# A change to a kernel

A Trainium2 kernel in raw Bass for eight cores. Each change is traced through the code before it is run; then its result is given, and at the end why.

## The inputs

From the reference program:

~~~python
D_MODEL = 2048
BATCH = 1
SEQ = 1024
DEPTH = 1
CHUNK = 64
N_MEM = 256
EPS = 1e-6
A_HEADS = 16
A_KV_HEADS = 2
A_HEAD_DIM = 64
WINDOW = 128
WINDOW_CHUNKS = WINDOW // CHUNK
A_WIDTH = A_HEADS * A_HEAD_DIM
B_HEADS = 4
B_HEAD_DIM = 128
B_WIDTH = B_HEADS * B_HEAD_DIM
IDX_HEADS = 4
IDX_DIM = 64
TOPK_MAX = 256
Q_BLOCK = 128
C_HEADS = 4
C_HEAD_DIM = 128
C_WIDTH = C_HEADS * C_HEAD_DIM
MIX_WIDTH = A_WIDTH + B_WIDTH + C_WIDTH
N_BUCKETS = 32
MAX_DISTANCE = 1024
N_BIAS_HEADS = A_HEADS + B_HEADS
SPLIT_SIZES = (A_WIDTH, A_KV_HEADS * A_HEAD_DIM, A_KV_HEADS * A_HEAD_DIM,
               B_WIDTH, B_WIDTH, B_WIDTH,
               IDX_HEADS * IDX_DIM, IDX_DIM, IDX_HEADS,
               C_WIDTH, MIX_WIDTH)
IN_WIDTH = sum(SPLIT_SIZES)
kernel_name = "hybrid_chunk_causal_swa_dsa_memory_block"
_drawn_inputs = setup_inputs
def setup_inputs(seed: int = 0) -> dict:
    key = jax.random.key(seed)
    ks = jax.random.split(key, 10)
    f32 = jnp.float32
    x = jax.random.normal(ks[0], (BATCH, SEQ, D_MODEL), f32)
    mem = jax.random.normal(ks[1], (BATCH, N_MEM, D_MODEL), f32)
    g_norm = 1.0 + 0.01 * jax.random.normal(ks[2], (DEPTH, D_MODEL), f32)
    w_in = jax.random.normal(ks[3], (DEPTH, D_MODEL, IN_WIDTH), f32) * D_MODEL ** -0.5
    sinks = jax.random.normal(ks[4], (DEPTH, A_HEADS), f32)
    rel_bias = 0.5 * jax.random.normal(ks[5], (N_BUCKETS, N_BIAS_HEADS), f32)
    g_mem = 1.0 + 0.01 * jax.random.normal(ks[6], (DEPTH, D_MODEL), f32)
    w_mem_kv = jax.random.normal(ks[7], (DEPTH, D_MODEL, 2 * C_WIDTH), f32) * D_MODEL ** -0.5
    w_out = jax.random.normal(ks[8], (DEPTH, MIX_WIDTH, D_MODEL), f32) * MIX_WIDTH ** -0.5
    g_final = 1.0 + 0.01 * jax.random.normal(ks[9], (D_MODEL,), f32)
    return {"x": x, "mem": mem, "g_norm": g_norm, "w_in": w_in, "sinks": sinks,
            "rel_bias": rel_bias, "g_mem": g_mem, "w_mem_kv": w_mem_kv,
            "w_out": w_out, "g_final": g_final}
def setup_inputs(seed=0):
    import zlib
    import numpy as np
    out = dict(_drawn_inputs(seed))
    spreads = {}
    factors = {'g_norm': 8.0, 'sinks': 8.0, 'g_mem': 8.0, 'g_final': 5.571}
    for name, (base, spread) in spreads.items():
        noise = np.random.default_rng([zlib.crc32(name.encode()), seed]).standard_normal(out[name].shape)
        drawn = base * np.exp(spread * noise) if base else spread * noise
        out[name] = __import__('jax').numpy.asarray(drawn.astype(out[name].dtype))
    for name, factor in factors.items():
        out[name] = (out[name] * factor).astype(out[name].dtype)
    return out
~~~

## The kernel

This version passes the check below. Parts that the changes do not touch are left out, as marked.

~~~python
import math
from contextlib import ExitStack
import concourse.bass as bass
from concourse import mybir
F32 = mybir.dt.float32
F32R = mybir.dt.float32r
BF16 = mybir.dt.bfloat16
F16 = mybir.dt.float16
I32 = mybir.dt.int32
ALU = mybir.AluOpType
ACT = mybir.ActivationFunctionType
AX = mybir.AxisListType
P = 128
CORES = 8
SEQ, D = 1024, 2048
KT = D // P
NB = SEQ // P
NMEM = 256
EPS = 1e-6
CHUNK = 64
NCHUNK = SEQ // CHUNK
TOPK = 256
ROUNDS = 32
NBUCKET, MAXDIST = 32, 1024
AH, BH, CH, IH = 16, 4, 4, 4
PAIRS = AH // 2
A_SCALE = 64 ** -0.5
BC_SCALE = 128 ** -0.5
IDX_SCALE = 64 ** -0.5
IW_SCALE = IH ** -0.5
MASKED = -3.0e38
BARRED = -1.0e38
C_AQ, C_AK, C_AV = 0, 1024, 1152
C_BQ, C_BK, C_BV = 1280, 1792, 2304
C_IQ, C_IK, C_IW = 2816, 3072, 3136
C_CQ, C_GATE = 3140, 3652
IQW = IH * CHUNK + IH
QW = IQW + 256 + 512
FIXED, FREE = 5, 3
SLOTS = 1 + FIXED + FREE
SLOT_PLACE = [0] + list(range(NB))
SLOT_COLS = SLOTS * P
GROUPS = [(0, P), (P, P * (1 + FIXED))] + [(P * (1 + FIXED + i), P * (2 + FIXED + i)) for i in range(FREE)]
def halves(core):
    low = [i <= core // 2 for i in range(1, FREE + 1)]
    blocks = list(range(FIXED)) + [i if low[i - 1] else FIXED + i - 1 - core // 2 for i in range(1, FREE + 1)]
    return low, blocks
OWN_TILES = 3 * KT + KT // 2
S_EARLY, S_INDEX = 6, 8
GROUP = [5, 5, 6, 5, 5, 6, 8, 8]
GROUP_END = [sum(GROUP[:g + 1]) for g in range(len(GROUP))]
T_A = [(m, half) for half in range(2) for m in range(PAIRS)]
T_C = [(m, half) for half in range(2) for m in range(12, 16)]
T_B = [(m, half) for half in range(2) for m in range(8, 12)]
T_ORDER = T_A + T_C + T_B
T_BETWEEN = 4
# ... lines 57 to 86 left out
PLAN = plan()
AT = {entry: n for n, entry in enumerate(PLAN)}
ENTRIES = len(PLAN)
NRAW, NW, NX, NXW, NRING, NMT = 5, 4, 3, 4, 12, 4
NSQ = 5
WARM = 10
WW = 1032
LOOK = 6
def tile_width(kind):
    return {"Q": QW, "IK": KT * CHUNK, "q": 512}.get(kind, 1024)
def has_tile(kind, i):
    return kind in ("Q", "q", "O", "MK", "U", "V", "T") or (kind == "IK" and i == 0)
TILES = [n for n, (kind, i) in enumerate(PLAN) if has_tile(kind, i)]
TILE = {n: t for t, n in enumerate(TILES)}
KIND = [PLAN[n][0] for n in TILES]
SPLIT = [kind not in ("q", "V") for kind in KIND]
IN_RING = [SPLIT[t] and KIND[t] != "IK" for t in range(len(TILES))]
LAST_USE = [n + 1 if PLAN[n][0] == "MK" else n for n in TILES]
RING_TILES = [t for t in range(len(TILES)) if IN_RING[t]]
RING = {t: r for r, t in enumerate(RING_TILES)}
SPLITS = [0]
for _t in range(len(TILES)):
    SPLITS.append(SPLITS[-1] + SPLIT[_t])
SPLIT_TILES = [t for t in range(len(TILES)) if SPLIT[t]]
def split_step(t):
    if KIND[t] == "IK":
        return AT["Q", KT - 3]
    r = RING[t]
    if r < NW - 1:
        return -1
    free = 0 if r < NW else LAST_USE[RING_TILES[r - NW]] + 1
    return max(free, TILES[t] - LOOK)
SPLIT_AT = {}
# ... lines 120 to 123 left out
CHOOSE_BESIDE = {0: (4,), 5: (1, 2, 4), 6: (1, 3, 5), 8: (1, 3, 5, 7)}
CHOOSE_AT = []
# ... lines 126 to 128 left out
BY_POOL = [KIND[t] == "O" and (split_step(t) in CHOOSE_AT or PLAN[split_step(t)][0] == "q" and split_step(t) > AT["O", 4])
           for t in range(len(TILES))]
AHEAD_AT = AT["S", S_EARLY - 2]
AHEAD = [TILE[AT["O", i]] for i in range(NRAW)]
POOL_LOWS, DVE_LOWS = [0], [0]
# ... lines 134 to 136 left out
TILE_FROM, W_TILES, X_TILES = {}, 0, 0
# ... lines 138 to 144 left out
M0, T0 = AT["MK", 0], AT["T", 0]
A_L_AT = [M0 + 4 * j for j in range(PAIRS)]
A_T_AT = [n + 3 for n in A_L_AT]
A_V_AT = [n + 5 for n in A_L_AT]
A_Y_AT = [n + 7 for n in A_L_AT]
C_L_AT = [T0 + 1, T0 + 4]
C_T_AT = [T0 + 4, T0 + 7]
C_V_AT = [T0 + 6, T0 + 11]
C_Y_AT = [T0 + 8, T0 + 13]
B_S_AT = [T0 + 2, T0 + 5]
B_P_AT = [T0 + 10, T0 + 11, T0 + 12, T0 + 13, T0 + 14]
CQ_AT = M0 + 1
KZ_AT, AQ_AT = AT["O", 52], AT["O", 54]
SCORE_AT = [AT["q", S_EARLY + 1], AT["S", S_EARLY], AT["q", S_EARLY + 2], AT["S", S_EARLY + 1]]
SUMS_AT = AT["q", S_INDEX]
TURN_AT = [AT["O", 0], AT["O", 1]]
W_AT = AT["O", 2]
CHOSEN_AT = [M0 + 2 + 2 * i for i in range(8)]
STEP_DONE = [6 + 3 * r for r in range(ROUNDS)]
NARROWED = STEP_DONE[-1]
CONSTS = 96
MASK_MOVE_AT = AT["MK", 10]
BIAS_AT = AT["MV", 12]
PIECES = 2 * (NMEM // P)
PIECE = D // 2
PIECE_AT = [AT["O", i] for i in (2, 8, 14, 20)]
PIECE_WAIT = 5
MEM_RSTD_AT = AT["O", 28]
MEM_TURN_AT = AT["O", 36]
TA_BUILD_AT, TB_BUILD_AT = AT["q", S_INDEX], AT["S", S_INDEX - 1]
TA_AT = [AT["O", i] for i in (18, 22, 26, 30)]
TA_MASK_AT = [n + 6 for n in TA_AT]
TB_AT = AT["O", 36]
GATE_AT = [AT["O", 33], AT["O", 49]]
SILU_AT = [AT["O", 36], AT["O", 50]]
PAIR_END = [AT["O", KT * (p + 1) - 1] + 1 for p in range(3)] + [M0]
KST_AT = AT["O", 12]
RES_AT = [AT["T", 7], AT["T", 9]]
GF_AT = [AT["U", 4], AT["U", 6]]
RECS_AT = AT["U", 2]
ST_AT = AT["O", GROUP_END[-1]]
ST_ACT = (4, 5, 8)
QUERY_AFTER_MEM = 15
B_EXP_AT, B_SUM_AT = B_S_AT[1] + 2, B_S_AT[1] + 4
B_Y_AT = AT["T", len(T_A) + len(T_C) - 1]
U_PLACES = ((0, 1, 2, 3), (4, 5, 6, 7))
LINE_AT = [AT["Q", 4], AT["Q", 12]]
BQ_AT, IQ_AT, OWN_SCALED_AT = AT["q", 0], AT["IK", 3], AT["IK", 0]
BQ_COPY_AT, IQ_COPY_AT = AT["IK", 1], AT["IK", 2]
V_ASK = {AT["U", 2 * p + 5]: p for p in range(6)}
V_ASK.update({AT["T", len(T_A) + T_BETWEEN + p - 6]: p for p in (6, 7)})
X_LEAD = 3
LINE_STORE_AT = AT["IK", 3]
LINE_L, LINE_H, LINE_F, LINE_A = 0, 192, 896, 1472
LINE = 1792
A_ROW, B_ROW, B_ROWS_AT, QB = LINE - LINE_A, 1536, 16 * (LINE - LINE_A), 4
LINE_STORES, TABLE_BUILDS = 1 + BH, 1 + len(GROUPS)
END_HALF = [AT["T", T_ORDER.index((11, half))] for half in range(2)]
FINAL = [(0, 512, 4), (512, 1024, 5), (1024, 1536, 2), (1536, 1792, 3), (1792, 2048, 3)]
EARLY = 2
FINAL_AT = [END_HALF[0] + 1, END_HALF[0] + 2]
class Semaphores:
    def __init__(self, sem):
# ... lines 208 to 254 left out
        self.q_low = sem("q_low")
        self.ikT_act = sem("ikT_act")
        self.ikT_dve = sem("ikT_dve")
        self.idx_ready = sem("idx_ready")
        self.relu_ready = sem("relu_ready")
        self.idx_added = sem("idx_added")
        self.w_scaled = sem("w_scaled")
        self.w_masked = sem("w_masked")
        self.narrowed = sem("narrowed")
        self.sel_done = sem("sel_done")
        self.mask_moved = sem("mask_moved")
        self.mask_max = sem("mask_max")
        self.tbm_ready = sem("tbm_ready")
        self.own_evac = sem("own_evac")
        self.gate_tanh = sem("gate_tanh")
        self.sg_ready = sem("sg_ready")
        self.st_evA = sem("st_evA")
        self.st_evD = sem("st_evD")
        self.zeroed = sem("zeroed")
# ... lines 274 to 277 left out
        self.aq_turned = sem("aq_turned")
# ... lines 279 to 345 left out
def turned_at(m):
    return m + 1 if m < 8 else m - 3 if m >= 12 else m + 5
def y_bank_cols(m):
    a = P * (m - 8) if 8 <= m < 12 else 256 + P * (m % 2)
    return slice(a, a + P)
def hybrid_layer(nc, xT, xwT, x_rows, x_own, memT, mem_rows, gains, w_stream, sinks, rel_bias, one_hot, picks_in, free_in, g_final,
                 mask_b, mask_a, out):
    ctx = ExitStack()
    with ctx:
        line_dram = nc.dram_tensor("line_dram", (B_ROWS_AT + BH * QB * B_ROW,), F32, kind="Internal").ap()
        ta_dram = nc.dram_tensor("ta_dram", (AH, CHUNK, 256), F32, kind="Internal").ap()
        tb_dram = nc.dram_tensor("tb_dram", (BH * QB, CHUNK // QB, SLOT_COLS), F32, kind="Internal").ap()
        KB = 1024
        end = [(nc.sbuf_base + 31) // 32 * 32]
        def at(name, shape, dt, offset):
            return nc.alloc_sbuf_tensor_at(name, shape, dt, offset=offset)
        def take(nbytes):
            end[0] += nbytes
            return end[0] - nbytes
        WH, WL = take(NW * 4 * WW), take(NW * 4 * WW)
# ... lines 366 to 368 left out
        NATIVE = take(4 * KB)
        wk_raw = at("wk_raw", [P, 2, 512], F32, NATIVE)
        wv_even = at("wv_even", [P, 1024], F32, NATIVE)
        OWN_HI, OWN_LO = take(8 * KB), take(8 * KB)
# ... lines 373 to 376 left out
        RH, RL = take(NRING * 4 * KB), take(NRING * 4 * KB)
# ... lines 378 to 393 left out
        TB = at("TB", [P, 2, SLOT_COLS], F32, RH + 16 * KB)
# ... lines 395 to 402 left out
        TA = at("TA", [P, AH, 256], F32, RL + 16 * KB)
        SB = at("SB", [P, 2, SLOT_COLS], F32, RL + 16 * KB)
        UT = at("UT", [P, 2, 2, 512], F32, RL + 25 * KB)
        ST = at("ST", [P, SLOTS, 256], F32, RL + 32 * KB)
        SA = at("SA", [P, 2, 2, 257], F32, RL + 41 * KB)
        y = at("y", [P, 4, P], F32, RL + 41 * KB + 4128)
        A = take(9 * KB)
# ... lines 410 to 412 left out
        PT = at("PT", [P, 2, 512], F32, A)
        cqT = at("cqT", [P, CH, P], F32, A + 4 * KB)
        B = take(12 * KB)
# ... lines 416 to 423 left out
        C = take(8 * KB)
# ... lines 425 to 429 left out
        XS = take(4 * KB)
# ... lines 431 to 434 left out
        F = take(8 * KB)
# ... lines 436 to 440 left out
        upto = at("upto", [P, SEQ], F16, F + 2 * KB)
        msk = at("msk", [P, SLOT_COLS], F32, F)
        swapped = at("swapped", [P, FREE * P], F32, F + 4608)
        bqT = at("bqT", [P, BH, P], F32, take(2 * KB))
        iqT = at("iqT", [P, IH, P], F32, take(2 * KB))
        W = at("W", [P, SEQ], F32, take(4 * KB))
# ... lines 447 to 449 left out
        def small(name, n, dt=F32, parts=P):
            return at(name, [parts, n], dt, take((4 * n + 31) // 32 * 32))
# ... lines 452 to 465 left out
        count, quota, facing, cut, short = (picked[:, i:i + 1] for i in range(5))
# ... lines 467 to 476 left out
        banks = [ctx.enter_context(nc.psum_tensor(f"bank{i}", [P, n, 512], F32)) for i, n in enumerate((3, 2, 1, 2))]
# ... lines 478 to 480 left out
        s = Semaphores(lambda n: ctx.enter_context(nc.semaphore(n)))
        block = ctx.enter_context(nc.Block())
        def raw_of(t, a, z):
            return w_raw[:, SPLITS[t] % NRAW, a:z]
        def loaded(t):
            i = PLAN[TILES[t]][1]
            if KIND[t] == "q":
                return s.n_loaded[i % 2], 16 * (i // 2 + 1)
            if KIND[t] == "V":
                return s.n_loaded[i % 2], 16 * (KT // 2 + i // 2 + 1)
            return s.w_loaded[SPLITS[t] % NRAW], 16 * (SPLITS[t] // NRAW + 1)
        def ring_of(t):
            return RING[t] % NW
        def chunks(t, n):
            return t.rearrange("p (c k) -> p c k", c=n)
        def by_half(t, side):
            return t.rearrange("p (j s q) -> p j s q", j=4, s=2)[:, :, side, :]
        def keys_of(k, place):
            return [t[:, k % NRING, P * place:P * place + P] for t in (hn_hi, hn_lo)]
        @block.sync
        def _(sp):
            def tile(t):
# ... lines 503 to 508 left out
                if KIND[t] == "q":
                    k = PLAN[TILES[t]][1]
                    if k >= 2:
                        sp.wait_ge(s.w_used, AT["q", k - 2] + 1)
                    sp.dma_start(wk_raw[:, k % 2, :], src).then_inc(sem, 16)
                elif KIND[t] == "V":
                    p = PLAN[TILES[t]][1]
# ... lines 516 to 519 left out
                    else:
                        sp.wait_ge(s.cq_turned, 1)
                        sp.wait_ge(s.sq_done, PIECES)
                    sp.dma_start((wv_even, wv_odd)[p % 2][:, :], src).then_inc(sem, 16)
                else:
                    if SPLITS[t] >= NRAW:
# ... lines 526 to 528 left out
                        else:
                            sp.wait_ge(s.w_low_dve, DVE_LOWS[gone + 1])
                    sp.dma_start(raw_of(t, 0, w), src).then_inc(sem, 16)
            def xw_tile(k):
                if k >= NXW:
                    sp.wait_ge(s.xw_low, 2 * (k - NXW) + 2)
                    sp.wait_ge(s.wsq_done, k - NXW + 1)
                sp.dma_start(xw_raw[:, k % NXW, :], xwT[k]).then_inc(s.xw_loaded[k % NXW], 16)
            def x_tile(k):
                if k >= NX:
                    sp.wait_ge(s.x_low, k - NX + 1)
                    sp.wait_ge(s.xsq_done, k - NX + 1)
                sp.dma_start(x_raw[:, k % NX, :], xT[k]).then_inc(s.x_loaded[k % NX], 16)
            def along_line(first, *steps):
                return bass.AP(line_dram.tensor, line_dram.offset + first, [list(step) for step in steps])
            for n, (kind, i) in enumerate(PLAN):
# ... lines 545 to 581 left out
                if n in TA_AT:
# ... lines 583 to 587 left out
                    for rows, cols, first in ((slice(0, CHUNK), slice(0, 256), 0), (slice(CHUNK, P), slice(0, P), 0),
                                              (slice(CHUNK, P), slice(P, 256), CHUNK)):
                        src = ta_dram[heads, :, first:first + cols.stop - cols.start].rearrange("h p k -> p h k")
                        sp.dma_start(TA[rows, heads, cols], src).then_inc(s.ta_loaded[c], 16)
                if n == TB_AT:
                    for hp in range(2):
                        src = tb_dram[2 * QB * hp:2 * QB * hp + 2 * QB].rearrange("r q k -> (r q) k")
                        sp.dma_start(TB[:, hp, :], src).then_inc(s.tb_loaded, 16)
                if kind == "MK":
                    if i == 0:
                        sp.wait_ge(s.w_used, AT["S", 11] + 1)
                    if i >= NMT:
                        sp.wait_ge(s.memT_low, i - NMT + 1)
                    sp.dma_start(memT_raw[:, i % NMT, :], memT[i]).then_inc(s.memT_loaded[i % NMT], 16)
                if n == MASK_MOVE_AT:
                    sp.wait_ge(s.sel_done, 2)
                    sp.wait_ge(s.sg_ready, 2)
                    sp.wait_ge(s.aq_turned, 2)
                    L, H = slice(0, CHUNK), slice(CHUNK, P)
                    for dst, src in ((msk[L, 0:P], W[L, 0:P]), (msk[H, 0:P], W[L, 0:P]),
                                     (msk[L, P:P * (1 + FIXED)], W[H, 0:P * FIXED]), (msk[H, P:P * (1 + FIXED)], W[H, 0:P * FIXED]),
                                     (swapped[L, :], W[H, P * FIXED:SEQ]), (swapped[H, :], W[L, P * FIXED:SEQ])):
                        sp.dma_start(dst, src).then_inc(s.mask_moved, 16)
                if n in RES_AT:
                    c = RES_AT.index(n)
                    if c == 0:
                        sp.wait_ge(s.w_used, AT["MV", KT - 1] + 1)
                    cols = slice(1024 * c, 1024 * c + 1024)
                    sp.dma_start(h_res[:, cols], x_own[:, cols]).then_inc(s.xres_loaded, 16)
                if n in GF_AT:
                    c = GF_AT.index(n)
                    if c == 0:
# ... lines 620 to 635 left out
        def _(pool):
# ... lines 637 to 641 left out
            def low(t):
                pool.wait_ge(s.w_high, SPLITS[t + 1])
                pool.wait_ge(s.w_low_dve, DVE_LOWS[t])
                w = tile_width(KIND[t])
                pool.tensor_tensor(w_lo[:, ring_of(t), 0:w], raw_of(t, 0, w), w_hi[:, ring_of(t), 0:w].bitcast(F32), ALU.subtract)\
                    .then_inc(s.w_low, 1)
            for n in range(ENTRIES):
# ... lines 649 to 658 left out
                if n == BIAS_AT:
                    pool.wait_ge(s.mask_max, 1)
                    pool.wait_ge(s.tb_loaded, 32)
                    for hp in range(2):
                        pool.tensor_tensor(TB[:, hp, :], TB[:, hp, :], msk[:, :], ALU.add).then_inc(s.tbm_ready, 1)
        @block.scalar
        def _(act):
            def xw_high(k):
                act.wait_ge(s.xw_loaded[k % NXW], 16 * (k // NXW) + 16)
                g = gT[:, k:k + 1]
                act.activation(own_hi[:, k, :], xw_raw[:, k % NXW, 0:P], ACT.Copy, scale=g).then_inc(s.xw_high, 1)
                act.activation(win_hi[:, k, :], xw_raw[:, k % NXW, P:384], ACT.Copy, scale=g).then_inc(s.xw_high, 1)
            def xw_square(k):
                if k >= NSQ:
                    act.wait_ge(s.w_used, AT["Q", k - NSQ] + 1)
                act.activation(wsq[:, k % NSQ, :], xw_raw[:, k % NXW, :], ACT.Square).then_inc(s.wsq_done, 1)
            def x_high(k):
                act.wait_ge(s.x_loaded[k % NX], 16 * (k // NX) + 16)
                if k == 6:
                    act.wait_ge(s.line_done, 2)
                if k == 8:
                    act.wait_ge(s.w_used, AT["Q", KT - 1] + 1)
                if k == 11:
                    act.wait_ge(s.q_turned, 1)
                    act.wait_ge(s.iq_turned, 1)
                if k >= NRING:
                    act.wait_ge(s.w_used, AT["S", k - NRING] + 1)
                act.activation(hn_hi[:, k % NRING, :], x_raw[:, k % NX, :], ACT.Copy, scale=gT[:, k:k + 1]).then_inc(s.x_high, 1)
            def x_square(k):
                if k >= 3:
                    act.wait_ge(s.xsq_added, k - 2)
                dst = xsq_sum[:, :] if k == 0 else xsq[:, k % 2, :]
                act.activation(dst, x_raw[:, k % NX, :], ACT.Square).then_inc(s.xsq_done, 1)
            def high(t):
                act.wait_ge(*loaded(t))
                w = tile_width(KIND[t])
                if KIND[t] == "IK":
                    act.activation(ikw[:, :, 0, :], chunks(raw_of(t, 0, w), KT), ACT.Copy).then_inc(s.w_high, 1)
                    return
                if RING[t] >= NW:
                    act.wait_ge(s.w_used, LAST_USE[RING_TILES[RING[t] - NW]] + 1)
                act.activation(w_hi[:, ring_of(t), 0:w], raw_of(t, 0, w), ACT.Copy).then_inc(s.w_high, 1)
            def mem_high(k):
                act.wait_ge(s.memT_loaded[k % NMT], 16 * (k // NMT) + 16)
                if k >= NMT:
                    act.wait_ge(s.w_used, AT["MV", k - NMT] + 1)
                act.activation(memT_hi[:, k % NMT, :], memT_raw[:, k % NMT, :], ACT.Copy, scale=gT[:, KT + k:KT + k + 1])\
                   .then_inc(s.memT_high, 1)
            def split(n):
                for t in SPLIT_AT.get(n, []):
                    high(t)
                    if KIND[t] == "MK":
                        mem_high(PLAN[TILES[t]][1])
            def q_high(k):
                act.wait_ge(s.w_used, AT["q", k] + 1)
                if k == 0:
                    act.wait_ge(s.xw_low, 2 * KT)
                if k >= 2:
                    act.wait_ge(s.w_used, AT["S", k - 2] + 1)
                act.activation(q_hi[:, k % 2, :], bank[5], ACT.Copy).then_inc(s.q_high, 1)
            def y_high(m):
                act.wait_ge(s.y_turned, turned_at(m))
                if m == 0:
                    act.wait_ge(s.w_used, AT["O", OWN_TILES - 1] + 1)
                act.activation(yT_hi[:, m, :], bank[7][:, y_bank_cols(m)], ACT.Copy).then_inc(s.y_high, 1)
            def square_out(i):
                a, z = FINAL[i][0:2]
                act.wait_ge(s.h_ready, i + 1)
                act.activation(fin_junk[:, a:z], h_res[:, a:z], ACT.Square, accum_out=fssq[:, i:i + 1]).then_inc(s.sq_out, 1)
# ... lines 728 to 738 left out
            for n, (kind, i) in enumerate(PLAN):
# ... lines 740 to 768 left out
                if n == OWN_SCALED_AT:
                    act.wait_ge(s.wrstd_ready, 2)
                    act.wait_ge(s.w_used, AT["Q", KT - 1] + 1)
                    act.activation(bq[:, :], bank[1], ACT.Copy, scale=rs[:, 2:3]).then_inc(s.bq_ready, 1)
                    for r in range(2):
                        act.activation(iq_dup[:, :, r, :], chunks(bank[0][:, 0:IH * CHUNK], IH), ACT.Copy, scale=rs[:, 0:1])
                    act.activation(iw[:, :], bank[0][:, IH * CHUNK:IQW], ACT.Copy, scale=rs[:, 1:2]).then_inc(s.iq_ready, 1)
                if n == IQ_COPY_AT:
                    act.wait_ge(s.iq_turned, 1)
                    act.activation(iqT[:, :, :].rearrange("p h t -> p (h t)"), bank[2], ACT.Copy).then_inc(s.iqT_ready, 1)
                if n == SCORE_AT[0] - 1:
                    act.wait_ge(s.w_used, AT["IK", KT - 1] + 1)
                    act.activation(ikT[:, 512:SEQ], bank[7], ACT.Copy).then_inc(s.ikT_act, 1)
                if n == SUMS_AT:
                    act.wait_ge(s.ms_done, 1)
# ... lines 784 to 829 left out
                for p in range(4):
                    if n == PAIR_END[p]:
                        act.wait_ge(s.w_used, n)
                        if p == 0:
                            act.activation(aq[:, :], own_banks, ACT.Copy, scale=rs[:, 0:1]).then_inc(s.own_evac, 1)
                        elif p < 3:
                            act.activation(gsc[:, 1024 * (p - 1):1024 * p], own_banks, ACT.Copy, scale=rs[:, 3:4]).then_inc(s.own_evac, 1)
                        else:
                            act.activation(cq[:, :], bank[7], ACT.Copy, scale=rs[:, 2:3]).then_inc(s.own_evac, 1)
                for c in range(2):
                    if n == GATE_AT[c]:
                        act.wait_ge(s.own_evac, 2 + c)
                        if c == 1:
                            act.wait_ge(s.sg_ready, 1)
                        act.activation(etmp[:, :], gsc[:, 1024 * c:1024 * c + 1024], ACT.Tanh).then_inc(s.gate_tanh, 1)
                if n in TA_MASK_AT:
                    c = TA_MASK_AT.index(n)
                    act.wait_ge(s.ta_loaded[c], 48)
                    act.wait_ge(s.const_loaded, CONSTS)
                    for j in range(4):
                        v = TA[:, 4 * c:4 * c + 4, CHUNK * j:CHUNK * j + CHUNK]
                        last = act.activation(v, v, ACT.Identity, bias=maska[:, j:j + 1])
                    last.then_inc(s.ta_masked, 1)
                if n == ST_AT:
                    act.wait_ge(s.w_used, AT["S", KT - 1] + 1)
                    act.activation(ST[:, 0:2, :].rearrange("p a b -> p (a b)"), bank[0], ACT.Copy, scale=rstd[:, 0:1]).then_inc(s.st_evA, 1)
                    for slot in ST_ACT:
                        place = SLOT_PLACE[slot]
                        act.activation(ST[:, slot, :], bank[slot // 2][:, 256 * (slot % 2):256 * (slot % 2) + 256], ACT.Copy,
                                       scale=rstd[:, place:place + 1]).then_inc(s.st_evA, 1)
                if n == KZ_AT:
                    for g in range(3):
                        act.wait_ge(s.kz_turned, g + 1)
                        act.activation(kz_hi[:, :, g, :], chunks(bank[4 + g], 2), ACT.Copy).then_inc(s.kz_high, 1)
                if n == AQ_AT:
                    for i2 in range(2):
                        act.wait_ge(s.aq_turned, i2 + 1)
                        act.wait_ge(s.mrb_turned, 1)
                        act.wait_ge(s.zeroed, 3)
# ... lines 869 to 906 left out
                if n == T0:
                    act.wait_ge(s.w_used, T0)
                    for t in range(2):
                        act.activation(mv[:, t, :], bank[2 + t], ACT.Copy, scale=mrstd[:, t:t + 1]).then_inc(s.mv_ready, 1)
                if n == B_EXP_AT:
                    act.wait_ge(s.b_pick, 4)
# ... lines 913 to 919 left out
                for r in range(len(B_P_AT)):
                    if n == B_P_AT[r]:
# ... lines 922 to 926 left out
                        for slot in range(2 * r, min(2 * r + 2, SLOTS)) if r > 0 else ():
                            place = SLOT_PLACE[slot]
                            act.activation(PTB_hi[:, slot, :], bank[r % 2][:, 256 * (slot % 2):256 * (slot % 2) + 256], ACT.Copy,
                                           scale=rstd[:, place:place + 1]).then_inc(s.p_high, 1)
                if n > 0 and PLAN[n - 1][0] == "U" and PLAN[n - 1][1] % 2 == 1:
                    p = PLAN[n - 1][1] // 2
# ... lines 933 to 935 left out
                    act.activation(UT[:, p % 2, 0, :].rearrange("p (h s q) -> p s h q", h=BH, s=2),
                                   bank[0].rearrange("p (s h q) -> p s h q", h=BH, s=2), ACT.Copy, scale=gT[:, 2 * p:2 * p + 1]).then_inc(s.u_evA, 1)
                if n == B_Y_AT:
                    act.wait_ge(s.y_turned, KT)
# ... lines 940 to 953 left out
            for q in range(2):
                cols = slice(512 * q, 512 * q + 512)
                act.activation(out_s[:, cols], out_s[:, cols], ACT.Copy, scale=fin[:, 2:3]).then_inc(s.fin_act, 1)
        @block.vector
        def _(dve):
            def carry():
                dve.memset(pace[:, :], 0.0)
            def xw_low(k):
                dve.wait_ge(s.xw_high, 2 * k + 2)
                g = gT[:, k:k + 1]
                dve.scalar_tensor_tensor(out=own_lo[:, k, :], in0=xw_raw[:, k % NXW, 0:P], scalar=g, in1=own_hi[:, k, :].bitcast(F32),
                                         op0=ALU.mult, op1=ALU.subtract).then_inc(s.xw_low, 1)
                dve.scalar_tensor_tensor(out=win_lo[:, k, :], in0=xw_raw[:, k % NXW, P:384], scalar=g, in1=win_hi[:, k, :].bitcast(F32),
                                         op0=ALU.mult, op1=ALU.subtract).then_inc(s.xw_low, 1)
            def x_low(k):
                dve.wait_ge(s.x_high, k + 1)
                if k == 6:
                    dve.wait_ge(s.line_stored, 16 * LINE_STORES)
                dve.scalar_tensor_tensor(out=hn_lo[:, k % NRING, :], in0=x_raw[:, k % NX, :], scalar=gT[:, k:k + 1],
                                         in1=hn_hi[:, k % NRING, :].bitcast(F32), op0=ALU.mult, op1=ALU.subtract).then_inc(s.x_low, 1)
            def x_add(k):
                dve.wait_ge(s.xsq_done, k + 1)
                if k >= 2:
                    dve.wait_ge(s.xsq_added, k - 1)
                dve.tensor_tensor(xsq_sum[:, :], xsq_sum[:, :], xsq[:, k % 2, :], ALU.add).then_inc(s.xsq_added, 1)
            def low(t):
                dve.wait_ge(s.w_high, SPLITS[t + 1])
                w = tile_width(KIND[t])
                if KIND[t] == "IK":
                    dst, hi, raw = ikw[:, :, 1, :], ikw[:, :, 0, :], chunks(raw_of(t, 0, w), KT)
                else:
                    dst, hi, raw = w_lo[:, ring_of(t), 0:w], w_hi[:, ring_of(t), 0:w], raw_of(t, 0, w)
                dve.tensor_tensor(dst, raw, hi.bitcast(F32), ALU.subtract).then_inc(s.w_low_dve, 1)
            def mem_low(k):
                dve.wait_ge(s.memT_high, k + 1)
                dve.scalar_tensor_tensor(out=memT_lo[:, k % NMT, :], in0=memT_raw[:, k % NMT, :], scalar=gT[:, KT + k:KT + k + 1],
                                         in1=memT_hi[:, k % NMT, :].bitcast(F32), op0=ALU.mult, op1=ALU.subtract).then_inc(s.memT_low, 1)
            def split(n):
                for t in SPLIT_AT.get(n, []):
                    if not BY_POOL[t]:
                        low(t)
                    if KIND[t] == "MK":
                        mem_low(PLAN[TILES[t]][1])
            def refine(r, m, fix, sem, done):
                dve.wait_ge(sem, done + 1)
                dve.tensor_tensor(fix, r, r, ALU.mult).then_inc(sem, 1)
                dve.wait_ge(sem, done + 2)
                carry()
                dve.scalar_tensor_tensor(out=fix, in0=fix, scalar=-0.5, in1=m, op0=ALU.mult, op1=ALU.mult).then_inc(sem, 1)
                dve.wait_ge(sem, done + 3)
                carry()
            def inverse_root(r, root, m, fix, rooted, sem, ready):
                dve.wait_ge(rooted, 1)
                dve.reciprocal(r, root).then_inc(sem, 1)
                refine(r, m, fix, sem, 0)
                dve.scalar_tensor_tensor(out=r, in0=fix, scalar=1.5, in1=r, op0=ALU.add, op1=ALU.mult).then_inc(ready, 1)
                dve.wait_ge(ready, 1)
            barred = maskb[:, :].rearrange("p (c o) -> p c o", o=1).to_broadcast([P, NCHUNK, CHUNK])
            def choose(r):
                if r == 0:
                    dve.wait_ge(s.w_masked, 1)
                    dve.tensor_scalar(count_junk[:, :], W[:, :], 0.0, 0.0, ALU.is_ge, ALU.add, accum_out=count).then_inc(s.narrowed, 1)
                    dve.wait_ge(s.narrowed, 1)
                    dve.tensor_scalar(short, count, TOPK - 0.5, 2.0, ALU.is_ge, ALU.mult).then_inc(s.narrowed, 1)
                    dve.wait_ge(s.narrowed, 2)
                    dve.tensor_scalar(facing, short, -1.0, None, ALU.add).then_inc(s.narrowed, 1)
                    dve.tensor_scalar(quota, short, TOPK - SEQ / 2 - 0.5, SEQ - TOPK + 0.5, ALU.mult, ALU.add).then_inc(s.narrowed, 1)
                    dve.wait_ge(s.narrowed, 4)
                    carry()
                    dve.tensor_scalar(W[:, :], W[:, :], facing, None, ALU.mult).then_inc(s.narrowed, 1)
                    dve.memset(cand[:, 1:2], 1 << (ROUNDS - 2)).then_inc(s.narrowed, 1)
                    return
                now, then = cand[:, r % 2:r % 2 + 1], cand[:, 1 - r % 2:2 - r % 2]
                bit = 1 << (ROUNDS - 1 - r)
                dve.wait_ge(s.narrowed, STEP_DONE[r - 1])
                carry()
                dve.tensor_scalar(count_junk[:, :], W[:, :], now.bitcast(F32), 0.0, ALU.is_ge, ALU.add, accum_out=count).then_inc(s.narrowed, 1)
                dve.wait_ge(s.narrowed, STEP_DONE[r] - 2)
                dve.tensor_scalar(drop, count, quota, float(bit), ALU.is_lt, ALU.mult).then_inc(s.narrowed, 1)
                dve.wait_ge(s.narrowed, STEP_DONE[r] - 1)
                carry()
                dve.tensor_scalar(then, now, bit >> 1, drop, ALU.bitwise_xor, ALU.bitwise_xor).then_inc(s.narrowed, 1)
            def chosen(i):
                dve.wait_ge(s.narrowed, NARROWED + (0, 2, 3, 5, 6, 7, 8, 8)[i])
                if i == 0:
                    carry()
                    dve.tensor_scalar(cut, cand[:, ROUNDS % 2:ROUNDS % 2 + 1].bitcast(F32), facing, None, ALU.mult).then_inc(s.narrowed, 1)
                    dve.tensor_scalar(W[:, :], W[:, :], facing, None, ALU.mult).then_inc(s.narrowed, 1)
                elif i == 1:
                    dve.tensor_scalar(tied[:, :], W[:, :], cut, 0.0, ALU.is_gt, ALU.add, accum_out=count).then_inc(s.narrowed, 1)
                elif i == 2:
                    dve.tensor_scalar(short, count, -1.0, TOPK + 0.5, ALU.mult, ALU.add).then_inc(s.narrowed, 1)
                    dve.tensor_scalar(tied[:, :], W[:, :], cut, None, ALU.is_equal).then_inc(s.narrowed, 1)
                elif i == 3:
                    dve.tensor_tensor_scan(upto[:, :], tied[:, :], tied[:, :], 0.0, ALU.add, ALU.max).then_inc(s.narrowed, 1)
                elif i == 4:
                    dve.scalar_tensor_tensor(out=upto[:, :], in0=upto[:, :], scalar=short, in1=tied[:, :], op0=ALU.is_lt,
                                             op1=ALU.mult).then_inc(s.narrowed, 1)
                elif i == 5:
                    dve.scalar_tensor_tensor(out=W[:, :], in0=W[:, :], scalar=cut, in1=upto[:, :], op0=ALU.is_gt,
                                             op1=ALU.max).then_inc(s.narrowed, 1)
                elif i == 6:
                    dve.tensor_scalar(W[:, :], W[:, :], 0.5, MASKED, ALU.is_lt, ALU.mult).then_inc(s.sel_done, 1)
                else:
                    dve.wait_ge(s.sel_done, 1)
                    dve.tensor_tensor(chunks(W[:, :], NCHUNK), chunks(W[:, :], NCHUNK), barred, ALU.min).then_inc(s.sel_done, 1)
            def q_low(k):
                dve.wait_ge(s.q_high, k + 1)
                dve.tensor_tensor(q_lo[:, k % 2, :], bank[5], q_hi[:, k % 2, :].bitcast(F32), ALU.subtract).then_inc(s.q_low, 1)
            def negated(h, count, ready, at_least, done):
                dve.wait_ge(ready, at_least)
                dve.tensor_scalar(neg[:, h:h + count], mx[:, h:h + count], -1.0, None, ALU.mult).then_inc(done, 1)
            def y_low(m, highs):
                dve.wait_ge(s.y_high, highs)
                dve.tensor_tensor(yT_lo[:, m, :], bank[7][:, y_bank_cols(m)], yT_hi[:, m, :].bitcast(F32), ALU.subtract).then_inc(s.y_low, 1)
            def gated(m, slot, cols, src, scale, last):
                ins = dve.scalar_tensor_tensor(out=y[:, slot, cols], in0=src, scalar=scale, in1=gsc[:, P * m + cols.start:P * m + cols.stop],
                                               op0=ALU.mult, op1=ALU.mult)
                if last:
                    ins.then_inc(s.y_done, 1)
            def residual(c):
                a, z, b = FINAL[c]
                if c < 2:
                    dve.wait_ge(s.w_used, END_HALF[0] + 1)
                elif c == 2:
                    dve.wait_ge(s.half_done, 1)
                else:
                    dve.wait_ge(s.w_used, ENTRIES)
                dve.wait_ge(s.xres_loaded, 32)
                dve.tensor_tensor(h_res[:, a:z], bank[b][:, a % 512:a % 512 + z - a], h_res[:, a:z], ALU.add).then_inc(s.h_ready, 1)
# ... lines 1084 to 1087 left out
            for n, (kind, i) in enumerate(PLAN):
# ... lines 1089 to 1136 left out
                if n == W_AT:
# ... lines 1138 to 1141 left out
                    dve.wait_ge(s.const_loaded, CONSTS)
                    dve.tensor_tensor(chunks(W[:, :], NCHUNK), chunks(W[:, :], NCHUNK), barred, ALU.add).then_inc(s.w_masked, 1)
                if n == MEM_RSTD_AT:
                    dve.wait_ge(s.sq_done, PIECES)
# ... lines 1146 to 1152 left out
                for c in range(2):
                    if n == SILU_AT[c]:
                        g = gsc[:, 1024 * c:1024 * c + 1024]
                        dve.wait_ge(s.gate_tanh, c + 1)
                        dve.scalar_tensor_tensor(out=g, in0=etmp[:, :], scalar=1.0, in1=g, op0=ALU.add, op1=ALU.mult).then_inc(s.sg_ready, 1)
                if n == ST_AT:
                    dve.wait_ge(s.w_used, AT["S", KT - 1] + 1)
                    for slot in range(2, SLOTS):
                        if slot not in ST_ACT:
                            place = SLOT_PLACE[slot]
                            dve.tensor_scalar(ST[:, slot, :], bank[slot // 2][:, 256 * (slot % 2):256 * (slot % 2) + 256],
                                              rstd[:, place:place + 1], None, ALU.mult).then_inc(s.st_evD, 1)
                if n == KZ_AT:
                    for g in range(3):
# ... lines 1167 to 1188 left out
                for j in range(PAIRS):
                    if n == A_V_AT[j]:
# ... lines 1191 to 1194 left out
                        if j == 0:
                            dve.wait_ge(s.sg_ready, 2)
                        dve.wait_ge(s.a_out, j + 1)
                        dve.wait_ge(s.a_rec, j + 1)
# ... lines 1199 to 1232 left out
                for c in range(2):
                    if n == C_L_AT[c]:
                        h = AH + 2 * c
                        dve.wait_ge(s.c_logits, c + 1)
                        dve.tensor_reduce(mx[:, h:h + 2], chunks(bank[3], 2), AX.X, ALU.max).then_inc(s.c_smax, 1)
                        negated(h, 2, s.c_smax, c + 1, s.c_neg)
                if n == BIAS_AT:
                    dve.wait_ge(s.mask_moved, 96)
                    dve.tensor_tensor(msk[:, P * (1 + FIXED):SLOT_COLS], W[:, P * FIXED:SEQ], swapped[:, :], ALU.max).then_inc(s.mask_max, 1)
                for hp in range(2):
                    if n == B_S_AT[hp]:
# ... lines 1244 to 1250 left out
                if n == B_S_AT[1]:
# ... lines 1252 to 1255 left out
                    dve.wait_ge(s.b_cand, 2)
                    dve.tensor_reduce(bm[:, :], mcand[:, :, :, :].rearrange("p a b c -> p (a b) c"), AX.X, ALU.max).then_inc(s.b_max, 1)
                    dve.wait_ge(s.b_max, 1)
                    dve.tensor_scalar(bn[:, :], bm[:, :], -1.0, None, ALU.mult).then_inc(s.b_neg, 1)
                    dve.wait_ge(s.b_neg, 1)
                    carry()
                    for hp in range(2):
                        dve.tensor_scalar(nv[:, hp, :], picks[:, 0, :], bn[:, hp:hp + 1], None, ALU.mult).then_inc(s.b_pick, 1)
                    dve.wait_ge(s.b_pick, 2)
                    for hp in range(2):
# ... lines 1266 to 1332 left out
            def three(dsts, hi, lo, rhs_hi, rhs_lo, start, stop):
                for d, r in zip(dsts, rhs_hi):
                    pe.matmul(d, hi, r, start=start, stop=False)
                for d, r in zip(dsts, rhs_lo):
                    pe.matmul(d, hi, r, start=False, stop=False)
                for d, r in zip(dsts, rhs_hi):
                    last = pe.matmul(d, lo, r, start=False, stop=stop)
                return last
            def split_ready(t):
                if BY_POOL[t]:
                    pe.wait_ge(s.w_low, POOL_LOWS[t + 1])
                else:
                    pe.wait_ge(s.w_low_dve, DVE_LOWS[t + 1])
            def parts(t, a, z):
                return [w[:, ring_of(t), a:z] for w in (w_hi, w_lo)]
            def turn(dst, srcs, done):
                for c, src in enumerate(srcs):
                    last = pe.transpose(dst[:, P * c:P * c + P], src, ident[:, :])
                last.then_inc(done, 1)
            def y_turn(ms):
                pe.wait_ge(s.y_done, turned_at(ms[-1]))
                for m in ms:
                    slot = m - 8 if 8 <= m < 12 else m % 2
                    last = pe.transpose(bank[7][:, y_bank_cols(m)], y[:, slot, :], ident[:, :])
                last.then_inc(s.y_turned, len(ms))
# ... lines 1358 to 1375 left out
            def index_keys(k):
                pe.wait_ge(s.x_low, k + 1)
                if k == 0:
                    pe.wait_ge(s.line_ready, 2)
                w = ikw[:, k, :, :].rearrange("p a b -> p (a b)")
                for part, t in enumerate((hn_hi, hn_lo)):
                    for f in range(2):
                        last = pe.matmul(bank[6 + f], w, t[:, k % NRING, 512 * f:512 * f + 512], start=k == 0 and part == 0,
                                         stop=k == KT - 1 and part == 1)
                return last
# ... lines 1386 to 1436 left out
            def memory_keys(t, k):
                split_ready(t)
                pe.wait_ge(s.memT_low, k + 1)
                if k == 0:
                    pe.wait_ge(s.st_evA, 1 + len(ST_ACT))
                    pe.wait_ge(s.st_evD, SLOTS - 2 - len(ST_ACT))
                mem = memT_hi[:, k % NMT, :], memT_lo[:, k % NMT, :]
                for h in range(CH):
                    hi, lo = parts(t, P * h, P * h + P)
                    dst = bank[h // 2][:, NMEM * (h % 2):NMEM * (h % 2) + NMEM]
                    last = three([dst], hi, lo, [mem[0]], [mem[1]], k == 0 and h % 2 == 0, k == KT - 1 and h % 2 == 1)
                return last
            def memory_values(t, k):
                hi, lo = parts(t, 512, 1024)
                for b in range(2):
                    rows = [m[:, k % NMT, P * b:P * b + P] for m in (memT_hi, memT_lo)]
                    last = three([bank[2 + b]], *rows, [hi], [lo], k == 0, k == KT - 1)
                return last
# ... lines 1455 to 1477 left out
            def sparse_values(t, p):
                pe.wait_ge(*loaded(t))
                pe.wait_ge(s.u_evA, p + 1)
                pe.wait_ge(s.u_evD, p + 1)
                for c in range(2):
                    rows = UT[:, p % 2, c, :]
                    for h in range(BH):
                        last = pe.matmul(bank[6][:, P * h:P * h + P], rows[:, P * h:P * h + P], (wv_even, wv_odd)[p % 2][:, 512 * c + P * h:512 * c + P * h + P],
                                         start=p == 0 and c == 0 and h == 0, stop=p == 7 and c == 1 and h == BH - 1)
                return last
# ... lines 1488 to 1625 left out
                        def keys(c):
                            return [[t[:, g, c, :].rearrange("p (e t) -> p e t", e=2)] for t in (kz_hi, kz_lo)]
# ... lines 1628 to 1691 left out
def own_order(core):
    import numpy as np
    return np.concatenate([CHUNK * c + np.arange(CHUNK) for c in (core, NCHUNK - 1 - core)])
def ROWS_OF(core):
    return own_order(core)
# ... lines 1697 to 1726 left out
def bucket(rel):
    half, exact = NBUCKET // 2, NBUCKET // 4
    n = abs(rel)
    if n < exact:
        b = n
    else:
        b = min(half - 1, exact + int(math.log(n / exact) / math.log(MAXDIST / exact) * (half - exact)))
    return b + (half if rel > 0 else 0)
# ... lines 1735 to 1765 left out
def build_program(nc):
    def given(name, shape, dt=F32):
        return nc.dram_tensor(name, shape, dt, kind="ExternalInput").ap()
# ... lines 1769 to 1784 left out
    out = nc.dram_tensor("out_rows", (P, D), F32, kind="ExternalOutput").ap()
# ... lines 1786 to 1827 left out
~~~

## The check

Each version is built for the chip and then run in the instruction-level simulator with its race detector on. The run must end, and the outputs must be finite and agree with the reference within bounds. A version can fail by a data race, a semaphore race, a deadlock, NaN or inf, wrong values, a read of memory that it has not written, or a refusal by the build. The simulator fills memory that was never written with NaN and refuses most reads of bytes that still belong to an earlier tile. The race detector takes semaphore waits and drains, with what follows from them, as order. Queue order serves between TensorE's matmuls and transposes, except in the row-tile case below; on another engine it does not order a compute instruction's write after an earlier compute instruction's read, whatever the distance. It also counts as data races, when nothing orders them, two engines on one PSUM bank and 32-partition quadrant, reads included; two matmuls from different row tiles of one tiling mode into one bank and quadrant; and two Pool instructions in which different Q7 cores both read or both write the same 16 partitions, the cores being counted from each operand's start partition. A wait on an engine's compute instruction covers its earlier compute instructions. Most reads of SBUF or PSUM bytes last written under another tensor's name are refused, padding included.

## Change 1, to the kernel above

~~~diff
--- before.py
+++ after.py
@@ -159,12 +159,12 @@
 SUMS_AT = AT["q", S_INDEX]
 TURN_AT = [AT["O", 0], AT["O", 1]]
 W_AT = AT["O", 2]
-CHOSEN_AT = [M0 + 2 + 2 * i for i in range(8)]
+CHOSEN_AT = [AT["O", 50] + 1, M0 + 2, M0 + 6, M0 + 10, M0 + 14, M0 + 18]
+UNTURN_AT, BAR_AT = AT["O", 50], M0 + 20
 STEP_DONE = [6 + 3 * r for r in range(ROUNDS)]
 NARROWED = STEP_DONE[-1]
 CONSTS = 96
-MASK_MOVE_AT = AT["MK", 10]
-BIAS_AT = AT["MV", 12]
+BIAS_AT = AT["MV", 13]
 PIECES = 2 * (NMEM // P)
 PIECE = D // 2
 PIECE_AT = [AT["O", i] for i in (2, 8, 14, 20)]
@@ -261,6 +261,7 @@
         self.w_scaled = sem("w_scaled")
         self.w_masked = sem("w_masked")
         self.narrowed = sem("narrowed")
+        self.unturned = sem("unturned")
         self.sel_done = sem("sel_done")
         self.mask_moved = sem("mask_moved")
         self.mask_max = sem("mask_max")
@@ -599,15 +600,6 @@
                     if i >= NMT:
                         sp.wait_ge(s.memT_low, i - NMT + 1)
                     sp.dma_start(memT_raw[:, i % NMT, :], memT[i]).then_inc(s.memT_loaded[i % NMT], 16)
-                if n == MASK_MOVE_AT:
-                    sp.wait_ge(s.sel_done, 2)
-                    sp.wait_ge(s.sg_ready, 2)
-                    sp.wait_ge(s.aq_turned, 2)
-                    L, H = slice(0, CHUNK), slice(CHUNK, P)
-                    for dst, src in ((msk[L, 0:P], W[L, 0:P]), (msk[H, 0:P], W[L, 0:P]),
-                                     (msk[L, P:P * (1 + FIXED)], W[H, 0:P * FIXED]), (msk[H, P:P * (1 + FIXED)], W[H, 0:P * FIXED]),
-                                     (swapped[L, :], W[H, P * FIXED:SEQ]), (swapped[H, :], W[L, P * FIXED:SEQ])):
-                        sp.dma_start(dst, src).then_inc(s.mask_moved, 16)
                 if n in RES_AT:
                     c = RES_AT.index(n)
                     if c == 0:
@@ -850,6 +842,21 @@
                         v = TA[:, 4 * c:4 * c + 4, CHUNK * j:CHUNK * j + CHUNK]
                         last = act.activation(v, v, ACT.Identity, bias=maska[:, j:j + 1])
                     last.then_inc(s.ta_masked, 1)
+                if n == UNTURN_AT:
+                    act.wait_ge(s.narrowed, NARROWED)
+                    act.activation(W[:, :], W[:, :], ACT.Copy, scale=facing).then_inc(s.unturned, 1)
+                if n == BAR_AT:
+                    act.wait_ge(s.narrowed, NARROWED + 9)
+                    act.activation(W[:, :], W[:, :], ACT.Copy, scale=MASKED).then_inc(s.sel_done, 2)
+                if n == BAR_AT + 1:
+                    act.wait_ge(s.sel_done, 2)
+                    act.wait_ge(s.sg_ready, 2)
+                    act.wait_ge(s.aq_turned, 2)
+                    L, H = slice(0, CHUNK), slice(CHUNK, P)
+                    for dst, src in ((msk[L, 0:P], W[L, 0:P]), (msk[H, 0:P], W[L, 0:P]),
+                                     (msk[L, P:P * (1 + FIXED)], W[H, 0:P * FIXED]), (msk[H, P:P * (1 + FIXED)], W[H, 0:P * FIXED]),
+                                     (swapped[L, :], W[H, P * FIXED:SEQ]), (swapped[H, :], W[L, P * FIXED:SEQ])):
+                        act.dma_start(dst, src).then_inc(s.mask_moved, 16)
                 if n == ST_AT:
                     act.wait_ge(s.w_used, AT["S", KT - 1] + 1)
                     act.activation(ST[:, 0:2, :].rearrange("p a b -> p (a b)"), bank[0], ACT.Copy, scale=rstd[:, 0:1]).then_inc(s.st_evA, 1)
@@ -1034,29 +1041,31 @@
                 carry()
                 dve.tensor_scalar(then, now, bit >> 1, drop, ALU.bitwise_xor, ALU.bitwise_xor).then_inc(s.narrowed, 1)
             def chosen(i):
-                dve.wait_ge(s.narrowed, NARROWED + (0, 2, 3, 5, 6, 7, 8, 8)[i])
                 if i == 0:
+                    dve.wait_ge(s.narrowed, NARROWED)
                     carry()
                     dve.tensor_scalar(cut, cand[:, ROUNDS % 2:ROUNDS % 2 + 1].bitcast(F32), facing, None, ALU.mult).then_inc(s.narrowed, 1)
-                    dve.tensor_scalar(W[:, :], W[:, :], facing, None, ALU.mult).then_inc(s.narrowed, 1)
                 elif i == 1:
+                    dve.wait_ge(s.narrowed, NARROWED + 1)
+                    dve.wait_ge(s.unturned, 1)
                     dve.tensor_scalar(tied[:, :], W[:, :], cut, 0.0, ALU.is_gt, ALU.add, accum_out=count).then_inc(s.narrowed, 1)
                 elif i == 2:
+                    dve.wait_ge(s.narrowed, NARROWED + 2)
                     dve.tensor_scalar(short, count, -1.0, TOPK + 0.5, ALU.mult, ALU.add).then_inc(s.narrowed, 1)
                     dve.tensor_scalar(tied[:, :], W[:, :], cut, None, ALU.is_equal).then_inc(s.narrowed, 1)
+                    dve.tensor_scalar(quota, cut, BARRED / 2, None, ALU.is_gt).then_inc(s.narrowed, 1)
                 elif i == 3:
+                    dve.wait_ge(s.narrowed, NARROWED + 5)
+                    dve.tensor_tensor(short, short, quota, ALU.mult).then_inc(s.narrowed, 1)
                     dve.tensor_tensor_scan(upto[:, :], tied[:, :], tied[:, :], 0.0, ALU.add, ALU.max).then_inc(s.narrowed, 1)
                 elif i == 4:
+                    dve.wait_ge(s.narrowed, NARROWED + 7)
                     dve.scalar_tensor_tensor(out=upto[:, :], in0=upto[:, :], scalar=short, in1=tied[:, :], op0=ALU.is_lt,
                                              op1=ALU.mult).then_inc(s.narrowed, 1)
-                elif i == 5:
-                    dve.scalar_tensor_tensor(out=W[:, :], in0=W[:, :], scalar=cut, in1=upto[:, :], op0=ALU.is_gt,
-                                             op1=ALU.max).then_inc(s.narrowed, 1)
-                elif i == 6:
-                    dve.tensor_scalar(W[:, :], W[:, :], 0.5, MASKED, ALU.is_lt, ALU.mult).then_inc(s.sel_done, 1)
                 else:
-                    dve.wait_ge(s.sel_done, 1)
-                    dve.tensor_tensor(chunks(W[:, :], NCHUNK), chunks(W[:, :], NCHUNK), barred, ALU.min).then_inc(s.sel_done, 1)
+                    dve.wait_ge(s.narrowed, NARROWED + 8)
+                    dve.scalar_tensor_tensor(out=W[:, :], in0=W[:, :], scalar=cut, in1=upto[:, :], op0=ALU.is_le,
+                                             op1=ALU.is_gt).then_inc(s.narrowed, 1)
             def q_low(k):
                 dve.wait_ge(s.q_high, k + 1)
                 dve.tensor_tensor(q_lo[:, k % 2, :], bank[5], q_hi[:, k % 2, :].bitcast(F32), ALU.subtract).then_inc(s.q_low, 1)
~~~

### Trace

1. The hunks in order.
 - `CHOSEN_AT` shrinks from 8 entries to 6: `AT["O", 50] + 1`, M0+2, M0+6, M0+10, M0+14, M0+18. `UNTURN_AT` and `BAR_AT = M0 + 20` are new, `MASK_MOVE_AT` goes, and `BIAS_AT` moves from MV 12 to MV 13.
 - Semaphore `unturned` is added.
 - The six mask DMAs leave the sync queue.
 - Scalar gains W *= facing, W *= MASKED (`sel_done` +2), and the six DMAs at `BAR_AT + 1`.
 - `chosen` gets new waits, no Vector W*facing, a `quota` step, and a final op is_le then is_gt. The min with `barred` goes.

2. Entry positions. `A_L_AT = M0 + 4*j` and `C_L_AT` follow T0. `MASK_MOVE_AT` was `AT["MK", 10]` and `BIAS_AT` was `AT["MV", 12]`. `LAST_USE` for MK is n+1, so MK and MV alternate: MK i at M0+2i, MV i at M0+2i+1, and T0 = M0+32. The old move was at M0+20, and old chosen(7) at M0+16. Now chosen(5) is at M0+18, BAR at M0+20, DMAs at M0+21 and BIAS at M0+27.

3. Counts of `narrowed`. Choose(0) increments count 1, short 2, facing 3, quota 4, W 5, cand 6, so `STEP_DONE[0]` = 6. Each later round adds 3, and `STEP_DONE[31]` = 99 = NARROWED. New chosen: i=0 gives 100; i=1 gives 101; i=2 has three ops and gives 104; i=3 has two ops and gives 106; i=4 gives 107; i=5 gives 108. The waits are NARROWED+1 = 100, +2 = 101, +5 = 104, +7 = 106, +8 = 107, and Scalar waits +9 = 108. All match exactly.

4. Does every wait have its increments when one queue runs entries in order? Scalar at `UNTURN_AT` (O 50) waits for 99, which needs every choose round done by Vector. `CHOOSE_AT` is in omitted lines. Previously chosen(0) ran at M0+2 and waited 99. Now chosen(0) runs at O50+1, so all rounds must be placed at or before entry O 50, or at least before Scalar stalls something Vector needs. `OWN_TILES` = 56, so O runs to 55. `CHOOSE_BESIDE` names entries within groups. The sizes sum 5+5+6+5+5+6+8+8 = 48, so `GROUP_END` ends at 48 and `ST_AT` = O 48. Patterns 5: three rounds, 6: three, 8: four, 0: one.

5. Can that count place 32 rounds by O 50? Groups give 3+3+3+3+3+3+4+4 = 26 if each group contributes its own row. The key 0 with (4,) suggests the S-entry group index or a remainder size. Each S entry may come after several O entries; S has 16 entries. The extra rounds could sit beside q or S entries. If the last choose came after O 50, Scalar would stall at 99 while Vector waits on later w_high from Scalar: a hang. The choice rests on lines 126 to 128, which are not shown. `BY_POOL` indicates that O tiles whose split step is in `CHOOSE_AT` are split by Pool. The author set `UNTURN_AT` at O 50, which is after `GROUP_END[-1]` = 48. With row 0 for the first group the rows give 24, and one round at each of the eight S entries in the region would add 8 further rounds, giving 32. This agrees with a schedule ending by S 15, before O 48, but is not proved by the shown lines.

6. Neighbours on the stall. At O 50 Scalar also has `SILU_AT[1]`'s counterpart on Vector, which waits for `gate_tanh` 2 issued by Scalar at O 49, before UNTURN. Vector reaches the last rounds before O 50 if step 5 holds, so Scalar's wait is met. Within one entry, split on Vector waits for w_high from Scalar, whose split position relative to UNTURN is not fully visible. The rounds being before O 50 makes this harmless.

7. Scalar's BAR at M0+20 waits for 108, from Vector at M0+18. Could Vector at or before M0+18 need Scalar work from M0+20 or later? Vector's split at n ≤ M0+18 needs Scalar's split at the same n, already passed in order. `A_V_AT[2]` = M0+13 and `A_Y_AT[3]` = M0+19 use Scalar outputs from their own earlier stages. No cycle is seen.

8. W races. Scalar's UNTURN reads and writes W after `narrowed` 99, which covers Vector's last W reading in round 31 and the earlier `facing` at 3. Vector chosen(1) waits `unturned` 1 before reading W. Chosen(0) reads `facing` and `cand` only; Scalar also reads `facing`, and two reads do not conflict. Chosen(5) writes W in place, waits 107, and Scalar waits 108. DMAs follow `sel_done` ≥ 2, an increment of 2 on a compute instruction; the passing code already has `last.then_inc(s.y_turned, len(ms))`, an increment above one on TensorE. The act queue itself waits on it, so its DMAs see W complete.

9. `quota` rewrite. Its last reader is round 31's drop, at narrowed 98; chosen(2) waits 101. `quota` is read at i=3 after 104. `short` is written at i=2 and read at i=3 after 104, then at i=4 after 106. `count` is written at i=1 after 100 and read after 101. `tied` is read by the scan (105, 106) after its write by 104. `upto` at i=4 waits 106. Scalar-pointer freshness: the passing code puts `carry()` before some scalar uses and omits it before others such as `cut` at i=1, where semaphores order the write.

10. Does removing the min with `barred` still mask? W had barred added, where maskb is presumably 0 or BARRED (-1e38). Chunks that are barred hold about -1e38 (scores absorbed). If a query has at least 256 allowed keys, cut is a real score and barred entries fall below it: is_le is 1, upto 0, so 1 > 0 = 1 and W*MASKED = -3e38. Kept entries: W > cut gives 0 > 0 = 0, times MASKED = -0.0. Tied kept: 1 > 1 = 0. Tied dropped: 1 > 0 = 1. Correct.

11. With fewer than 256 allowed, the 256th is a barred entry, so cut = -1e38. All allowed are > cut and kept. Tied barred: `quota` = (cut > -5e37) = 0, short = 0, and upto < 0 is false for values ≥ 1 and for the untied zeros, so upto = 0 and barred entries get 1 > 0 = 1, masked. Do all barred entries equal -1e38? One ulp there is about 1e31, so scores vanish. Entries with cut above BARRED/2 leave short times 1. Can barred entries exceed cut? No, since all are equal. Exactly 256 allowed: cut is real or, by the search's quota, the 256th largest; fine. The old mask value for barred positions was min(kept, barred), -1e38 or MASKED; now -3e38.

12. Is -3e38 added to TB safe? Pool adds msk to TB finitely; -3e38 plus a bias stays above -3.4e38. Dropped keys had MASKED before, so every later consumer already took it. A slot fully masked previously held -1e38 or -3e38; likely each query's maxima are taken over all slots, and each query sees its own chunk, so the maximum is finite. `swapped` and W are combined by max: for a key pair across halves, both forms remain non-positive masks. The max with -0.0 is zero. Identical role.

13. Reversed order for `facing` = -1: `cut` and W are multiplied by facing, both back to true sign, as before. Scalar's Copy with a pointer scale is exact for ±1. `facing` is an F32 slice of `picked` with P rows; `act.activation(..., scale=gT[:, k:k+1])` is the same form. `scale=MASKED` is an immediate; 1*-3e38 is finite.

14. DMAs from Scalar. `mask_moved` reaches 96 for BIAS at M0+27, as before. msk and swapped live in F, overlapping `upto` (F + 2 KB) and perhaps etmp or others; the old waits `sel_done` 2, `sg_ready` 2, `aq_turned` 2 are kept. `upto`'s last read is chosen(5), covered via 108. Is `tied` in F too? Its last use precedes that. Vector's max at `BIAS_AT` writes msk after 96. msk's own region is otherwise as before. Scalar waiting `aq_turned` 2 is already met, since it waited at `AQ_AT` = O 54.

15. `BIAS_AT` on Pool and Vector moves to M0+27, before T0 = M0+32; `B_S_AT[0]` = T0+2 waits for `tbm_ready`. Pool has no later conflicting duty shown. TB overlaps ring SBUF only by earlier guards. Any reuse of the count junk and `cand` memory by Scalar work is in left-out lines, but neither ends later than before; only chosen's temporaries last from M0+2 to M0+18 instead of M0+12. `tied` is last read at M0+14 rather than M0+10, and its home (perhaps in C, XS or F) is unseen. If XS or x_raw space is reused by memory tiles after that, guards such as the mask wait may matter. W's home is its own.

16. is_le with fp32 output and upto F16 as in1: legal as in the earlier form with is_gt and max. The `quota` tensor_scalar has one op. `barred` is still used in `W_AT`.

17. Weighing: counts, values and buffer order close. The riskiest new access is Scalar's in-place rewrite of W at `UNTURN_AT`, closed by `act.wait_ge(s.narrowed, NARROWED)` and `dve.wait_ge(s.unturned, 1)`. The remaining risks are a hang if a choose round lies past O 50, and a temporary's reuse guard in unseen lines. The forecast is a pass.

Verdict before the run: it passes the check (chance of passing: 77 in 100).

### Result

The version passed the check. It also gave the right result on a Trainium2 chip.

## Why change 1 passed

A near version deadlocked:

~~~text
DeadlockException: Deadlock detected!
simulate(): machine quiescent with 9 timeline(s) still parked — deadlock:
  Core 0: ACT waits for SP, SP waits for ACT.
  Core 0: ACT is stuck at I-1415 (EventSemaphore, just before kernel.py:702): w_loaded0 (Sem237) is 272 and must be >= 288. SP I-514 (DMACopy, kernel.py:533) would add 16, but comes 7 instructions after I-506, where SP is stuck; 10 more instructions would add to it.
  Core 0: SP is stuck at I-506 (EventSemaphore, just before kernel.py:612): sel_done (Sem157) is 0 and must be >= 2. ACT I-1426 (Activation, kernel.py:860) would add 2, but comes 8 instructions after I-1415, where ACT is stuck.
[cut]
~~~

From that version to this one:

~~~diff
--- before.py
+++ after.py
@@ -165,5 +165,4 @@
 NARROWED = STEP_DONE[-1]
 CONSTS = 96
-MASK_MOVE_AT = AT["MK", 11]
 BIAS_AT = AT["MV", 13]
 PIECES = 2 * (NMEM // P)
@@ -602,13 +601,4 @@
                         sp.wait_ge(s.memT_low, i - NMT + 1)
                     sp.dma_start(memT_raw[:, i % NMT, :], memT[i]).then_inc(s.memT_loaded[i % NMT], 16)
-                if n == MASK_MOVE_AT:
-                    sp.wait_ge(s.sel_done, 2)
-                    sp.wait_ge(s.sg_ready, 2)
-                    sp.wait_ge(s.aq_turned, 2)
-                    L, H = slice(0, CHUNK), slice(CHUNK, P)
-                    for dst, src in ((msk[L, 0:P], W[L, 0:P]), (msk[H, 0:P], W[L, 0:P]),
-                                     (msk[L, P:P * (1 + FIXED)], W[H, 0:P * FIXED]), (msk[H, P:P * (1 + FIXED)], W[H, 0:P * FIXED]),
-                                     (swapped[L, :], W[H, P * FIXED:SEQ]), (swapped[H, :], W[L, P * FIXED:SEQ])):
-                        sp.dma_start(dst, src).then_inc(s.mask_moved, 16)
                 if n in RES_AT:
                     c = RES_AT.index(n)
@@ -859,4 +849,13 @@
                     act.wait_ge(s.narrowed, NARROWED + 9)
                     act.activation(W[:, :], W[:, :], ACT.Copy, scale=MASKED).then_inc(s.sel_done, 2)
+                if n == BAR_AT + 1:
+                    act.wait_ge(s.sel_done, 2)
+                    act.wait_ge(s.sg_ready, 2)
+                    act.wait_ge(s.aq_turned, 2)
+                    L, H = slice(0, CHUNK), slice(CHUNK, P)
+                    for dst, src in ((msk[L, 0:P], W[L, 0:P]), (msk[H, 0:P], W[L, 0:P]),
+                                     (msk[L, P:P * (1 + FIXED)], W[H, 0:P * FIXED]), (msk[H, P:P * (1 + FIXED)], W[H, 0:P * FIXED]),
+                                     (swapped[L, :], W[H, P * FIXED:SEQ]), (swapped[H, :], W[L, P * FIXED:SEQ])):
+                        act.dma_start(dst, src).then_inc(s.mask_moved, 16)
                 if n == ST_AT:
                     act.wait_ge(s.w_used, AT["S", KT - 1] + 1)
~~~

The easiest place to break was the mask move, because it waits for a value that the Scalar queue now produces. In this version the move sits on that same queue: `if n == BAR_AT + 1:` with `act.wait_ge(s.sel_done, 2)` comes after `act.activation(W[:, :], W[:, :], ACT.Copy, scale=MASKED).then_inc(s.sel_done, 2)`. Its producer is therefore earlier in the same instruction stream, and the sync queue never stops for `sel_done`.

The near version kept `sp.wait_ge(s.sel_done, 2)` on the sync queue at `AT["MK", 11]`. The message shows SP stuck at I-506 with `sel_done` 0. The increment, ACT I-1426, comes 8 instructions after I-1415, where ACT waits for `w_loaded0` to reach 288 from 272. SP I-514, the load that would add 16, stands 7 instructions behind I-506. Each queue holds what the other needs. Removing the SP block lets the weight load issue, so Scalar reaches its own mask step.

The arithmetic on W is also ordered: `act.wait_ge(s.narrowed, NARROWED)` precedes Scalar's turn of W, `dve.wait_ge(s.unturned, 1)` precedes Vector's next read of it, and `act.wait_ge(s.narrowed, NARROWED + 9)` follows the last Vector write. The rule, that a queue stopped at a wait issues nothing behind it, comes from the code and the message.

The trace in hindsight. The forecast was right, but the trace did not test the real risk: step 7 checked only Vector against Scalar, and step 14 checked the moved DMAs without asking what a wait on `sel_done` would do to weight loads on the sync queue.

Step 12, "maxima are taken over all slots, and each query sees its own chunk", was not shown from printed lines. Steps 4 to 6 left the position of the last choose round to omitted lines, and step 15 left the temporaries' homes there. The simulator pass settles for this build that no such hang or race occurs. The counts 99, 100, 101, 104, 106, 107 and 108 recount correctly.

To carry over. When a producer moves to another engine's queue, check every queue that waits for it: if that queue also issues loads which the producer's queue needs first, the two can deadlock. Follow the wait, the later loads and the increment by program position.
